# A change to a kernel

A Trainium2 kernel in raw Bass. Each change is traced through the code before it is run; then its result is given, and at the end why.

## The inputs

From the reference program:

~~~python
D_MODEL = 1024
BATCH = 1
SEQ = 256
DEPTH = 2
D_MIX = D_MODEL
D_FF = 2816
NSA_HEADS = 8
NSA_KV_GROUPS = 2
NSA_HEAD_DIM = 64
NSA_GROUP_SIZE = NSA_HEADS // NSA_KV_GROUPS
NSA_OUT = NSA_HEADS * NSA_HEAD_DIM
NSA_KV_DIM = NSA_KV_GROUPS * NSA_HEAD_DIM
CMP_BLOCK = 32
CMP_STRIDE = 16
SLC_BLOCK = 64
SLC_TOPK = 8
WINDOW = 512
Q_BLOCK = 128
POOL_WINDOWS = (2, 4, 8, 16)
POOL_GROUPS = 4
POOL_GROUP_DIM = 64
POOL_DIM = POOL_GROUPS * POOL_GROUP_DIM
GLA_HEADS = 4
GLA_KEY_DIM = 32
GLA_VAL_DIM = 64
GLA_GATE_RANK = 16
GLA_TAU = 16.0
GLA_CHUNK = 64
GLA_QK = GLA_HEADS * GLA_KEY_DIM
GLA_OUT = GLA_HEADS * GLA_VAL_DIM
IN_SPLITS = (NSA_OUT, NSA_KV_DIM, NSA_KV_DIM, NSA_KV_DIM, NSA_KV_DIM, NSA_KV_DIM, NSA_KV_DIM,
             3 * NSA_HEADS, POOL_DIM, GLA_QK, GLA_QK, GLA_OUT, GLA_GATE_RANK, GLA_OUT)
D_IN = NSA_OUT + 6 * NSA_KV_DIM + 3 * NSA_HEADS + POOL_DIM + 2 * GLA_QK + 2 * GLA_OUT + GLA_GATE_RANK
ALPHA = (2.0 * DEPTH) ** 0.25
LN_EPS = 1e-5
def setup_inputs(seed=0):
    out = dict(first_inputs(seed))
    for name, value in second_inputs(seed + 1).items():
        if name != "x":
            out[name + "_2"] = value
    return out
def setup_inputs(seed=0):
    import zlib
    import numpy as np
    out = dict(_drawn_inputs(seed))
    spreads = {}
    factors = {'gla_ba': 4.08, 'gla_norm_g': 3.192}
    for name, (base, spread) in spreads.items():
        noise = np.random.default_rng([zlib.crc32(name.encode()), seed]).standard_normal(out[name].shape)
        drawn = base * np.exp(spread * noise) if base else spread * noise
        out[name] = __import__('jax').numpy.asarray(drawn.astype(out[name].dtype))
    for name, factor in factors.items():
        out[name] = (out[name] * factor).astype(out[name].dtype)
    return out
~~~

## The kernel

This version passes the check below. Parts that the changes do not touch are left out, as marked.

~~~python
from contextlib import ExitStack
import math
import concourse.bass as bass
from concourse import mybir
F32 = mybir.dt.float32
F32R = mybir.dt.float32r
BF16 = mybir.dt.bfloat16
ALU = mybir.AluOpType
ACT = mybir.ActivationFunctionType
AX = mybir.AxisListType
P = 128
D = 1024
KT = D // P
SEQ = 256
TT = SEQ // P
# ... lines 16 to 19 left out
RMS_EPS = 1e-6
# ... lines 21 to 24 left out
CW = 256
# ... lines 26 to 36 left out
        self.sem, self.per = ctx.enter_context(nc.semaphore(name)), per
    def count(self, turn, k):
        assert 0 <= k < self.per
        return turn * self.per + k + 1
class Chain:
    def __init__(self, eng, sem):
        self.eng, self.sem, self.n = eng, sem, 0
    def mark(self, ins):
        self.n += 1
        ins.then_inc(self.sem, 1)
        return self.n
    def wait(self, n=None):
        self.eng.wait_ge(self.sem, self.n if n is None else n)
    def link(self, ins):
        self.mark(ins)
        self.wait()
# ... lines 53 to 173 left out
def two_block_model(nc, w, out, upto="all", debug=None, stop_after=None):
# ... lines 175 to 184 left out
    def sb(name, shape, dt=F32):
        return ctx.enter_context(nc.sbuf_tensor(name, shape, dt))
    def signal(name, per):
        return Signal(ctx, nc, name, per)
    def semaphore(name):
# ... lines 190 to 194 left out
    aT_hi = sb("aT_hi", [P, KT, SEQ], F32R)
    aT_lo = sb("aT_lo", [P, KT, SEQ], F32R)
# ... lines 197 to 199 left out
    NW = 10
    ws = [sb(f"ws{k}", [P, 2048]) for k in range(NW)]
    consts = sb("consts", [P, N_CONST])
    zrow = sb("zrow", [1, 512], BF16)
    ones = sb("ones", [P, 1])
    small = sb("small", [P, 640])
    ps = ctx.enter_context(nc.psum_tensor("ps", [P, 8, 512], F32))
    c_at = {name: slice(a, b) for name, (a, b) in CONST_AT.items()}
    ident = consts[:, c_at["ident"]]
# ... lines 209 to 226 left out
    turned = signal("turned_by_pe", 2 * TT)
    aT_hi_set = signal("aT_hi_set", 2 * TT)
    aT_lo_set = signal("aT_lo_set", 2 * TT)
    act_chain = semaphore("act_chain")
    dve_chain = semaphore("dve_chain")
# ... lines 232 to 255 left out
    def load_chunk(sp, n):
        if n >= RAW:
            sp.wait_ge(lo_ready, n - RAW + 1)
        for piece in plan[n]:
            if piece[0] == "half":
                _, g, r, src = piece
                dst = raw[64 * g:64 * g + 64, n % RAW, r * D:(r + 1) * D]
            else:
                dst, src = slot_view(raw, n, piece), piece[3]
# ... lines 265 to 278 left out
    def product(pe, dst, l_hi, l_lo, r_hi, r_lo, start, stop):
# ... lines 280 to 284 left out
    def features_product(pe, n, bank, turn=0, tiles=2, xpass=None):
# ... lines 286 to 294 left out
    def tokens_product(pe, n, bank, width=CW):
# ... lines 296 to 344 left out
        features_product(pe, n0, 4, xpass=xpass)
# ... lines 346 to 385 left out
    def hidden_vector(dve, n, hid, buf, bank, gate, turn=0, step=0, war=True):
# ... lines 387 to 414 left out
    def ffn_sync(sp, l, j):
# ... lines 416 to 420 left out
        with sp.Fori(0, (FF_STEPS - 1) // 2) as it:
            for b in range(2):
                n = n0 + 2 + 3 * b
                for q, m in ((0, wg), (1, wu)):
                    wait_slot(sp, n + q, it)
                    src = m[:, bass.ds((1 + b) * CW + it * (2 * CW), CW)].rearrange("(k p) c -> p k c", p=P)
                    sp.dma_start(slot_view(raw, n + q, plan[n + q][0]), src).then_inc(raw_landed[(n + q) % RAW], 16)
                wait_slot(sp, n + 2, it)
                src = wd[bass.ds(b * CW + it * (2 * CW), CW), :].rearrange("(r p) c -> p r c", p=P)
# ... lines 430 to 436 left out
        features_product(pe, n0, 4, xpass=xpass)
# ... lines 438 to 489 left out
    def mlp_sync(sp, i):
# ... lines 491 to 493 left out
        with sp.Fori(0, (MLP_STEPS - 1) // 3) as it:
            for b in range(3):
                n = n0 + 1 + 2 * b
                wait_slot(sp, n, it)
                src = w1[:, bass.ds((1 + b) * CW + it * (3 * CW), CW)].rearrange("(k p) c -> p k c", p=P)
                sp.dma_start(slot_view(raw, n, plan[n][0]), src).then_inc(raw_landed[n % RAW], 16)
                wait_slot(sp, n + 1, it)
                src = w2[bass.ds(b * CW + it * (3 * CW), CW), :].rearrange("(r p) c -> p r c", p=P)
                sp.dma_start(slot_view(raw, n + 1, plan[n + 1][0]), src).then_inc(raw_landed[(n + 1) % RAW], 16)
        load_chunk(sp, n0 + 2 * MLP_STEPS - 1)
    def turn_tensor(pe, xpass, src, ready, scaled=False):
# ... lines 505 to 531 stand in the diff
    stats = small[:, 0:24].rearrange("p (t a b) -> p t a b", a=2, b=6)
    mv = small[:, 24:28].rearrange("p (t a) -> p t a", a=2)
    ve = small[:, 28:30]
    rstd = small[:, 30:32]
    mhalf = small[:, 34:66]
    eps_d = small[:, 32:33]
    def norm_vector(dve, q, scale, n_last):
        ch = Chain(dve, dve_chain)
        ch.n = dve_steps[0]
        for t in range(TT):
# ... lines 542 to 546 left out
            ch.wait(m)
            ch.link(nc.vector.bn_aggr(mv[:, t, :], stats[:, t, :, :].rearrange("p a b -> p (a b)")))
            nc.vector.tensor_scalar(ve[:, t:t + 1], mv[:, t, 1:2], LN_EPS / ALPHA ** 2, None, ALU.add).then_inc(ln_var.sem, 1)
# ... lines 550 to 729 left out
            nc.tensor.matmul(ps[:, 4, s], la[:, s], consts[:, c_at["upto"]], start=True, stop=True)
            last = nc.tensor.matmul(ps[:, 4, SEQ + t * P:SEQ + (t + 1) * P], consts[:, c_at["after"]], la[:, s],
                                    start=True, stop=True)
# ... lines 733 to 837 left out
        ch = Chain(act, act_chain)
        ch.n = act_steps[0]
        act.wait_ge(la_pre.sem, la_pre.count(l, 0))
        ch.link(nc.scalar.activation(absz, ps[:, 3, 0:SEQ], ACT.Abs))
        ch.link(nc.scalar.activation(absz, absz, ACT.Exp, scale=-1.0))
# ... lines 843 to 880 left out
    def mix_vector(dve, l):
        n0 = start["mix", l]
        ch = Chain(dve, dve_chain)
        ch.n = dve_steps[0]
        for m in range(11):
# ... lines 886 to 888 left out
            if m in (2, 3):
# ... lines 890 to 892 left out
                for r in range(2):
                    rows = slice(64 * r, 64 * r + 64)
                    src = window_view(ps[rows, m, :], r)
# ... lines 896 to 974 left out
        def peaks(e):
# ... lines 976 to 980 left out
            src = [ps[:, b0, 0:P], ps[:, b0, P:384], ps[:, b0 + 1, 0:P], ps[:, b0 + 1, P:384],
# ... lines 982 to 1022 left out
    M = ws[9].rearrange("p (t c) -> p t c", c=D)
    junk = ws[1].rearrange("p (t c) -> p t c", c=D)
    pre_g = ws[7][:, 0:D]
    diag = ws[7][:, D:D + 2 * P].rearrange("p (t s) -> p t s", t=TT)
# ... lines 1027 to 1044 left out
    def prenorm_scalar(act, q):
        for t in range(TT):
            wait_x(act, q, t)
            nc.scalar.activation(junk[:, t, :], x[:, t, :], ACT.Square, accum_out=ss2[:, t:t + 1]).then_inc(pre_sq.sem, 1)
# ... lines 1049 to 1052 left out
        nc.vector.scalar_tensor_tensor(out=H[:, t, :], in0=x[:, t, :], scalar=ROOT_D, in1=pre_g, op0=ALU.mult, op1=ALU.mult)
    def token_factors(dve, q, t):
        dve.wait_ge(pre_rs.sem, pre_rs.count(q, t))
# ... lines 1056 to 1062 stand in the diff
    def prenorm_pool(pool, q):
        for t in range(TT):
            pool.wait_ge(pre_sq.sem, pre_sq.count(q, t))
            nc.gpsimd.tensor_tensor(ve2[:, t:t + 1], ss2[:, t:t + 1], eps_d, ALU.add).then_inc(pool_chain, 1)
            pool_steps[0] += 1
            pool.wait_ge(pool_chain, pool_steps[0])
            nc.gpsimd.tensor_tensor(rs2[:, t:t + 1], ve2[:, t:t + 1], mhalf[:, 0:1], ALU.pow).then_inc(pre_rs.sem, 1)
# ... lines 1070 to 1077 left out
        ch = Chain(dve, dve_chain)
        ch.n = dve_steps[0]
# ... lines 1080 to 1106 left out
    def addnorm_pool(pool, a):
        if a:
            pool.wait_ge(add_done.sem, add_done.count(a - 1, TT - 1))
        pool.dma_start(gb[:, 1, :], w["norm_g_2"][a // 2, 1 + 2 * (a % 2):2 + 2 * (a % 2), :].to_broadcast([P, D])).then_inc(add_gain.sem, 16)
        if a + 1 < 2 * DEPTH_2:
            load_pre_gain(pool, a + 1)
        for t in range(TT):
            pool.wait_ge(add_var.sem, add_var.count(a, t))
            nc.gpsimd.tensor_tensor(rs3[:, t:t + 1], ve3[:, t:t + 1], mhalf[:, 0:1], ALU.pow).then_inc(add_rs.sem, 1)
    add_last = []
    for i in range(DEPTH_2):
        add_last += [start["out", i] + 3, start["mlp", i] + 2 * MLP_STEPS - 1]
# ... lines 1119 to 1160 stand in the diff
    def loader(pool):
        def load(dst, src):
            pool.dma_start(dst, src).then_inc(m_landed, 16)
# ... lines 1164 to 1170 left out
    def mixer_tensor(pe, i, xpass, xpass_out):
        wait_turned(pe, xpass)
# ... lines 1173 to 1175 left out
        ch = Chain(act, act_chain)
        ch.n = act_steps[0]
# ... lines 1178 to 1181 left out
        ch = Chain(dve, dve_chain)
        ch.n = dve_steps[0]
# ... lines 1184 to 1189 left out
    og = ws[5].rearrange("p (t c) -> p t c", c=D)
# ... lines 1191 to 1208 left out
    taken = signal("values_taken", HN)
# ... lines 1210 to 1214 left out
    def mlstm_tensor(pe, i):
# ... lines 1216 to 1238 left out
        def scores(h):
# ... lines 1240 to 1245 left out
            for t in range(TT):
                last = nc.tensor.matmul(ps[:, 2 + b, t * P:(t + 1) * P], cgate[:, t, h:h + 1].to_broadcast([P, P]),
                                        ident, start=True, stop=True)
# ... lines 1249 to 1275 left out
    def mlstm_scalar(act, i, ch):
# ... lines 1277 to 1280 left out
        for m in range(1, 13):
            split_high(act, n0 + m + 3)
            b = (m - 1) % 4
            if m <= 4:
                act.wait_ge(weights_used, n0 + m + 1)
                dst = cols(0, 512 * (m - 1), 512 * m)
                nc.scalar.copy(dst, ps[:, b, :]).then_inc(ml_act.sem, 1)
            elif m >= 9:
                act.wait_ge(weights_used, n0 + m + 1)
                c = slice(CW * (m - 9), CW * (m - 8))
                nc.scalar.activation(og[:, :, c], ps[:, b, :].rearrange("p (t c) -> p t c", t=TT), ACT.Tanh, scale=0.5).then_inc(ml_act.sem, 1)
# ... lines 1292 to 1295 left out
        def copies(h):
# ... lines 1297 to 1299 left out
            nc.scalar.copy(head_turned(h), ps[:, 4 + h % 2, 0:384]).then_inc(pT_act.sem, 1)
        for h in range(HN + 1):
            if h < HN:
                st, E = ml_st[:, h % 2, :], cols(6, 1024 * (h % 2) + 512, 1024 * (h % 2) + 896)
                act.wait_ge(peaked.sem, peaked.count(2, h))
                nc.scalar.activation(E[:, 0:P], E[:, 0:P], ACT.Exp, bias=st[:, 2:3])
                nc.scalar.activation(E[:, P:384], E[:, P:384], ACT.Exp, bias=st[:, 3:4])
# ... lines 1307 to 1312 stand in the diff
        wait_params(dve, i)
        dve.wait_ge(weights_used, n0 + 1)
        nc.vector.tensor_tensor(raw_g[:], ps[:, 7, :].rearrange("p (t c) -> p t c", t=TT)[:, :, 0:16],
                                gate_b.unsqueeze(1).to_broadcast([P, TT, 16]), ALU.add).then_inc(ml_pre.sem, 1)
# ... lines 1317 to 1329 left out
        nc.vector.scalar_tensor_tensor(out=lnf[:], in0=raw_g[:, :, 8:16], scalar=0.0, in1=absf[:], op0=ALU.min,
                                       op1=ALU.subtract).then_inc(ml_lf.sem, 1)
# ... lines 1332 to 1347 left out
        def weights(h):
# ... lines 1349 to 1355 left out
            nc.vector.tensor_tensor_reduce(out=Pw[:, P:384], in0=ps[:, b, P:384], in1=E[:, P:384], scale=0.125, scalar=0.0,
                                           op0=ALU.mult, op1=ALU.add, accum_out=st[:, 7:8]).then_inc(weighed.sem, 1)
# ... lines 1358 to 1362 left out
        def scaled(h):
            st, b = ml_st[:, h % 2, :], h % 2
            dve.wait_ge(summed.sem, summed.count(2, h))
            ch.mark(nc.vector.tensor_scalar(M4[:, 0, h, :], ps[:, 6 + b, 0:P], st[:, 10:11], None, ALU.mult))
            nc.vector.tensor_scalar(M4[:, 1, h, :], ps[:, 6 + b, P:SEQ], st[:, 11:12], None, ALU.mult).then_inc(taken.sem, 1)
        for h in range(HN + 1):
            if h < HN:
                peaks(h)
# ... lines 1371 to 1378 stand in the diff
    kT8 = ws[2].rearrange("p (f s) -> p f s", s=SEQ)
    rope = param[:, 0:2 * ROT].rearrange("p (t a c) -> p t a c", t=TT, a=2)
    lam_p = param[:, 32:288]
    df_gain = param[:, 288:416]
# ... lines 1383 to 1386 left out
    LAMBDA_INIT = 0.8 - 0.6 * math.exp(-0.3 * 2)
# ... lines 1388 to 1400 left out
    df_gain_landed = semaphore("diff_gain_landed")
# ... lines 1402 to 1407 left out
        for v, src in ((0, ws[1]), (1, ws[3])):
# ... lines 1409 to 1434 left out
    def diff_scalar(act, i, ch):
# ... lines 1436 to 1451 left out
        for h in range(HN + 1):
# ... lines 1453 to 1459 left out
            if h:
                act.wait_ge(p_turned.sem, p_turned.count(3, h - 1))
                if h >= 3:
                    act.wait_ge(summed.sem, summed.count(3, h - 3))
# ... lines 1464 to 1469 stand in the diff
        wait_params(dve, i)
        ch.link(nc.vector.tensor_tensor_reduce(out=rt[:, 7, 0, :, :].rearrange("p h c -> p (h c)")[:, 0:64], in0=lam_p[:, 0:64],
                                               in1=lam_p[:, 64:128], scale=1.0, scalar=0.0, op0=ALU.mult, op1=ALU.add,
# ... lines 1473 to 1476 left out
        def rotate(v, tok):
# ... lines 1478 to 1484 left out
            ch.wait()
# ... lines 1486 to 1500 left out
        def peaks(h):
# ... lines 1502 to 1509 left out
            ch.wait()
            nc.vector.tensor_scalar(st[:, 4:8], st[:, 0:4], -0.125, None, ALU.mult).then_inc(peaked.sem, 1)
        def weights(h):
# ... lines 1513 to 1516 left out
            for t in range(TT):
                ch.mark(nc.vector.tensor_scalar(E[:, DIFF_PART[2 + t]], E[:, DIFF_PART[2 + t]], st[:, 14 + t:15 + t], None, ALU.mult))
            ch.wait()
            for t in range(TT):
                last = nc.vector.scalar_tensor_tensor(out=E[:, DIFF_PART[t]], in0=E[:, DIFF_PART[t]], scalar=st[:, 12 + t:13 + t],
                                                      in1=E[:, DIFF_PART[2 + t]], op0=ALU.mult, op1=ALU.add)
# ... lines 1523 to 1535 stand in the diff
    g_kbT = ws[8].rearrange("p (f s) -> p f s", s=SEQ)
    def by_head(k):
        return ws[k].rearrange("p (t h v) -> p t h v", t=TT, v=P)
    g_kb, g_k, g_v, g_z, g_dec, g_A, g_Y, g_T, g_TT = (by_head(k) for k in (2, 3, 4, 5, 6, 7, 1, 8, 9))
    g_value, g_kcdT, g_S2 = by_head(1), by_head(7), ws[8].rearrange("p (r c) -> p r c", r=2)
    g_Sd = ws[2][:, 0:D]
    levels = param[:, 0:LEVELS * P].rearrange("p (v s) -> p v s", s=P)
    g_gain = param[:, 768:896]
    conv_rows = param[0:96, 896:1024]
    conv_w = small[:, 488:584].rearrange("p (j f) -> p j f", j=4)
    a_log, dt_b = small[:, 584:592], small[:, 592:600]
    th = lambda k: small[:, 272 + 16 * k:288 + 16 * k].rearrange("p (t h) -> p t h", h=HN)
    g_g, g_ln, g_beta, g_gc, g_eg, g_es, g_brk, g_rkes = (th(k) for k in range(8))
# ... lines 1549 to 1554 stand in the diff
    gd_tap0, gd_conv, gd_silu = gp("first_tap", 12), gp("convolved", 12), gp("activated", 12)
# ... lines 1556 to 1562 stand in the diff
    gd_kbe, gd_kst = gp("beta_k_decayed", 4), gp("state_keys", 4)
    inv_y, inv_ys, inv_z, inv_t = (gp("inverse_right", 4 * LEVELS), gp("inverse_right_set", 4 * LEVELS),
                                   gp("inverse_both", 4 * LEVELS), gp("inverse_set", 4 * LEVELS))
    gd_val, gd_vals, gd_kcd, gd_kcds = gp("values", 4), gp("values_set", 4), gp("state_reads", 4), gp("state_reads_set", 4)
    gd_p1, gd_vn, gd_p2, gd_S = gp("read_of_state", 3), gp("new_values", 3), gp("state_gain", 3), gp("state", 3)
    gd_o1, gd_o1t, gd_o2, gd_o2t = gp("state_output", 3), gp("state_output_taken", 3), gp("chunk_output", 2), gp("chunk_output_taken", 2)
    UNITS = [(t, half) for t in range(TT) for half in range(2)]
    def gdn_pool(pool, i):
        j = i // 3
        load = loader(pool)
        load(levels[:], w["const_levels"].rearrange("p (v s) -> p v s", s=P))
        load(conv_rows, w["gdn_conv_2"][j].rearrange("j (f c) -> (j f) c", c=P))
# ... lines 1575 to 1583 stand in the diff
        tokens_product(pe, n0, 3, GDN_AB)
        nc.tensor.transpose(ps[:, 7, 0:96], conv_rows, ident[0:96, 0:96]).then_inc(gd_cwT.sem, 1)
        upto, after = consts[:, c_at["upto"]], consts[:, c_at["after"]]
        for m in range(1, 17):
# ... lines 1588 to 1593 stand in the diff
                tokens_product(pe, n0 + m, (m - 1) % 3)
            if m == 3:
                pe.wait_ge(gd_g.sem, gd_g.count(j, 0))
# ... lines 1597 to 1606 left out
                for u, (t, half) in enumerate(UNITS):
                    for q in range(4):
                        h = 4 * half + q
# ... lines 1610 to 1651 stand in the diff
                h = 4 * half + q
                last = nc.tensor.matmul(ps[:, u, q * P:(q + 1) * P], g_kT[:, h, s], g_qT[:, h, s], start=True, stop=True)
            last.then_inc(gd_at.sem, 1)
# ... lines 1655 to 1674 left out
        for u, (t, half) in enumerate(UNITS):
# ... lines 1676 to 1718 left out
    def gdn_scalar(act, i, ch):
# ... lines 1720 to 1733 left out
        for m in range(1, 17):
# ... lines 1735 to 1737 left out
            if m <= 12:
                for a in range(2):
                    f = 2 * (m - 1) + a
                    last = nc.scalar.activation(conv_dst(m)[:, a, :], ps[:, b, a * SEQ:(a + 1) * SEQ], ACT.Copy,
                                                scale=conv_w[:, 3, f:f + 1])
                last.then_inc(gd_tap0.sem, 1)
            else:
                c = slice(2 * (m - 13), 2 * (m - 12))
                nc.scalar.activation(g_z[:, :, c, :], ps[:, b, :].rearrange("p (t h v) -> p t h v", t=TT, v=P), ACT.Silu).then_inc(gd_z.sem, 1)
            if 2 <= m <= 13:
                activate(m - 1)
            if m == 4:
                act.wait_ge(gd_sums.sem, gd_sums.count(j, 0))
                for k, (dst, c) in enumerate(((g_eg, 0), (g_es, 16))):
                    nc.scalar.activation(dst[:], ps[:, 3, c:c + 16].rearrange("p (t h) -> p t h", h=HN), ACT.Exp).then_inc(gd_sexp.sem, 1)
                nc.scalar.activation(g_el[:], ps[:, 3, 32:64].rearrange("p (c h) -> p c h", h=HN), ACT.Exp).then_inc(gd_sexp.sem, 1)
                for u, (t, half) in enumerate(UNITS):
                    act.wait_ge(gd_D.sem, gd_D.count(j, u))
                    d = g_dec[:, t, 4 * half:4 * half + 4, :]
                    nc.scalar.activation(d, d, ACT.Exp).then_inc(gd_Dexp.sem, 1)
            if m in (6, 10):
# ... lines 1759 to 1779 stand in the diff
        nc.vector.tensor_tensor(g_g[:], ps[:, 3, :].rearrange("p (t c) -> p t c", t=TT)[:, :, 0:8],
                                dt_b.unsqueeze(1).to_broadcast([P, TT, HN]), ALU.add).then_inc(gd_u.sem, 1)
        dve.wait_ge(gd_cwT.sem, gd_cwT.count(j, 0))
        nc.vector.tensor_copy(conv_w[:], ps[:, 7, 0:96].rearrange("p (j f) -> p j f", j=4)).then_inc(gd_cw.sem, 1)
        dve.wait_ge(gd_lnset.sem, gd_lnset.count(j, 0))
        ch.link(nc.vector.scalar_tensor_tensor(out=g_g[:], in0=g_g[:], scalar=0.0, in1=g_ln[:], op0=ALU.max, op1=ALU.add))
# ... lines 1786 to 1790 left out
        for m in range(1, 17):
            split_low(dve, n0 + m + 3)
            b = (m - 1) % 3
            if m <= 12:
                dve.wait_ge(gd_tap0.sem, gd_tap0.count(j, m - 1))
                for s in range(1, 4):
# ... lines 1797 to 1802 left out
                    if s < 3:
                        ch.wait()
                last.then_inc(gd_conv.sem, 1)
            if m == 4:
                dve.wait_ge(gd_sexp.sem, gd_sexp.count(j, 2))
                ch.link(nc.vector.tensor_copy(g_gc[:], ps[:, 3, 0:16].rearrange("p (t h) -> p t h", h=HN)))
                for u, (t, half) in enumerate(UNITS):
                    dve.wait_ge(gd_rows.sem, gd_rows.count(j, u))
                    for q in range(4):
                        h = 4 * half + q
# ... lines 1813 to 1845 stand in the diff
            dve.wait_ge(gd_a.sem, gd_a.count(j, u))
            nc.vector.tensor_tensor(g_A[:, t, hs, :], ps[:, 4 + u, :].rearrange("p (h v) -> p h v", v=P), g_dec[:, t, hs, :],
                                    ALU.mult).then_inc(gd_as.sem, 1)
        for u, (t, half) in enumerate(UNITS):
            hs = slice(4 * half, 4 * half + 4)
# ... lines 1851 to 1856 left out
        for v in range(LEVELS):
            for u, (t, half) in enumerate(UNITS):
                hs = slice(4 * half, 4 * half + 4)
# ... lines 1860 to 1862 left out
                if v == 0:
                    nc.vector.tensor_tensor(g_kb[:, t, hs, :], g_kb[:, t, hs, :], four(g_eg[:, t, hs]), ALU.mult).then_inc(gd_kbe.sem, 1)
                    nc.vector.tensor_tensor(g_k[:, t, hs, :], g_k[:, t, hs, :], four(g_rkes[:, t, hs]), ALU.mult).then_inc(gd_kst.sem, 1)
            for u, (t, half) in enumerate(UNITS):
                hs = slice(4 * half, 4 * half + 4)
# ... lines 1868 to 1871 left out
                if 0 < v < LEVELS - 1:
                    ch.mark(nc.vector.tensor_tensor(g_T[:, t, hs, :], g_T[:, t, hs, :], ps[:, u, :].rearrange("p (h v) -> p h v", v=P),
                                                    ALU.subtract))
                nc.vector.tensor_tensor(g_TT[:, t, hs, :], g_TT[:, t, hs, :] if v else bc(ident),
# ... lines 1876 to 1881 stand in the diff
            nc.vector.tensor_copy(g_kcdT[:, t, hs, :], ps[:, 4 + u, :].rearrange("p (h v) -> p h v", v=P)).then_inc(gd_kcds.sem, 1)
        dve.wait_ge(gd_kcds.sem, gd_kcds.count(j, 3))
        ch.mark(nc.vector.memset(M[0:64, 0, :], 0.0))
        pair = lambda b, r=slice(0, P): ps[r, b:b + 2, :].rearrange("p b c -> p (b c)")
        dve.wait_ge(gd_sexp.sem, gd_sexp.count(j, 2))
        for c in range(4):
            t, r = c // 2, slice(64 * (c % 2), 64 * (c % 2) + 64)
            val = g_value[r, t, :, :].rearrange("p h v -> p (h v)")
            if c:
# ... lines 1891 to 1893 left out
                nc.vector.tensor_tensor(val, val, pair(0, r), ALU.subtract).then_inc(gd_vn.sem, 1)
# ... lines 1895 to 1898 left out
            if c < 3:
                dve.wait_ge(gd_p2.sem, gd_p2.count(j, c))
                if c:
                    ch.wait(m)
                    nc.vector.tensor_tensor(g_S2[:, (c + 1) % 2, :], g_Sd, pair(4), ALU.add).then_inc(gd_S.sem, 1)
# ... lines 1904 to 1906 left out
            if c:
                dve.wait_ge(gd_o1.sem, gd_o1.count(j, c - 1))
                nc.vector.tensor_tensor(M4[r, t, :, :], pair(2, r).rearrange("p (h v) -> p h v", v=P),
                                        eight(g_eg[r, t, :], 64), ALU.mult).then_inc(gd_o1t.sem, 1)
            if c % 2:
                dve.wait_ge(gd_o2.sem, gd_o2.count(j, t))
# ... lines 1913 to 1920 stand in the diff
            for j in range(2):
                if j == 1:
# ... lines 1923 to 1963 left out
    def _(sp):
# ... lines 1965 to 1983 left out
    def _(pool):
# ... lines 1985 to 2000 left out
    def _(act):
# ... lines 2002 to 2024 left out
    def _(dve):
# ... lines 2026 to 2030 left out
        for st in ST:
            if st[0] == "ffn":
                ffn_vector(dve, st[1], st[2])
            elif st[0] == "norm":
                scale, n_last = st[3]
# ... lines 2036 to 2052 left out
    def _(pe):
# ... lines 2054 to 2094 left out
~~~

## The check

Each version is built for the chip and then run in the instruction-level simulator with its race detector on. The run must end, and the outputs must be finite and agree with the reference within bounds. A version can fail by a data race, a semaphore race, a deadlock, NaN or inf, wrong values, a read of memory that it has not written, or a refusal by the build. The simulator fills memory that was never written with NaN and refuses most reads of bytes that still belong to an earlier tile. The race detector takes semaphore waits and drains, with what follows from them, as order. Queue order serves between TensorE's matmuls and transposes, except in the row-tile case below; on another engine it does not order a compute instruction's write after an earlier compute instruction's read, whatever the distance. It also counts as data races, when nothing orders them, two engines on one PSUM bank and 32-partition quadrant, reads included; two matmuls from different row tiles of one tiling mode into one bank and quadrant; and two Pool instructions in which different Q7 cores both read or both write the same 16 partitions, the cores being counted from each operand's start partition. A wait on an engine's compute instruction covers its earlier compute instructions. Most reads of SBUF or PSUM bytes last written under another tensor's name are refused, padding included.

## Change 1, to the kernel above

~~~diff
--- before.py
+++ after.py
@@ -505,27 +505,28 @@
         for t in range(TT):
             ready(pe, t)
             for half in range(2):
-                for q in range(4):
-                    k = 4 * half + q
-                    o, tile = ps[:, 4 + 2 * t + half, q * P:(q + 1) * P], src[:, t, k * P:(k + 1) * P]
-                    if scaled:
-                        last = nc.tensor.matmul(o, tile, diag[:, t, :], start=True, stop=True)
-                    else:
-                        last = nc.tensor.transpose(o, tile, ident)
-                last.then_inc(turned.sem, 1)
-    def turn_scalar(act, xpass):
-        for t in range(TT):
-            for half in range(2):
-                act.wait_ge(turned.sem, turned.count(xpass, 2 * t + half))
-                nc.scalar.copy(aT_hi[:, 4 * half:4 * half + 4, t * P:(t + 1) * P],
-                               ps[:, 4 + 2 * t + half, :].rearrange("p (q c) -> p q c", c=P)).then_inc(aT_hi_set.sem, 1)
-    def turn_vector(dve, xpass):
-        for t in range(TT):
-            for half in range(2):
-                dve.wait_ge(aT_hi_set.sem, aT_hi_set.count(xpass, 2 * t + half))
-                s = (slice(None), slice(4 * half, 4 * half + 4), slice(t * P, (t + 1) * P))
-                nc.vector.tensor_tensor(aT_lo[s], ps[:, 4 + 2 * t + half, :].rearrange("p (q c) -> p q c", c=P),
-                                        aT_hi[s].bitcast(F32), ALU.subtract).then_inc(aT_lo_set.sem, 1)
+                turn_bank(pe, src, t, half, scaled)
+    def turn_bank(pe, src, t, half, scaled=False):
+        for q in range(4):
+            k = 4 * half + q
+            o, tile = ps[:, 4 + 2 * t + half, q * P:(q + 1) * P], src[:, t, k * P:(k + 1) * P]
+            if scaled:
+                last = nc.tensor.matmul(o, tile, diag[:, t, :], start=True, stop=True)
+            else:
+                last = nc.tensor.transpose(o, tile, ident)
+        last.then_inc(turned.sem, 1)
+    BY_TILE = [(t, half) for t in range(TT) for half in range(2)]
+    def turn_scalar(act, xpass, order=BY_TILE):
+        for e, (t, half) in enumerate(order):
+            act.wait_ge(turned.sem, turned.count(xpass, e))
+            nc.scalar.copy(aT_hi[:, 4 * half:4 * half + 4, t * P:(t + 1) * P],
+                           ps[:, 4 + 2 * t + half, :].rearrange("p (q c) -> p q c", c=P)).then_inc(aT_hi_set.sem, 1)
+    def turn_vector(dve, xpass, order=BY_TILE):
+        for e, (t, half) in enumerate(order):
+            dve.wait_ge(aT_hi_set.sem, aT_hi_set.count(xpass, e))
+            s = (slice(None), slice(4 * half, 4 * half + 4), slice(t * P, (t + 1) * P))
+            nc.vector.tensor_tensor(aT_lo[s], ps[:, 4 + 2 * t + half, :].rearrange("p (q c) -> p q c", c=P),
+                                    aT_hi[s].bitcast(F32), ALU.subtract).then_inc(aT_lo_set.sem, 1)
     def wait_turned(pe, xpass):
         pe.wait_ge(aT_lo_set.sem, aT_lo_set.count(xpass, 2 * TT - 1))
     Z = ws[2].rearrange("p (t c) -> p t c", c=D)
@@ -1056,7 +1057,7 @@
         nc.vector.tensor_scalar(diag[:, t, :], ident, rs2[:, t:t + 1], None, ALU.mult).then_inc(pre_done.sem, 1)
     def load_pre_gain(pool, q):
         if q % 2:
-            pool.wait_ge(out_set.sem, out_set.count(q // 2, TT - 1))
+            pool.wait_ge(out_set.sem, out_set.count(q // 2, 1))
         elif q:
             pool.wait_ge(pre_done.sem, pre_done.count(q - 1, TT - 1))
         pool.dma_start(pre_g, w["norm_g_2"][q // 2, 2 * (q % 2):2 * (q % 2) + 1, :].to_broadcast([P, D])).then_inc(pre_gain.sem, 16)
@@ -1119,42 +1120,58 @@
     HN = 8
     param = gb[:, 0, :]
     m_landed = semaphore("mixer_parameters_landed")
-    out_ss = signal("mixer_head_squares", 1)
-    out_rs = signal("mixer_head_rsqrt", 1)
-    out_set = signal("mixer_output_set", TT)
-    ss_h, rs_h = small[:, 240:256], small[:, 256:272]
+    out_sq = signal("mixer_output_squares", 2)
+    out_ss = signal("mixer_head_squares", 2)
+    out_rs = signal("mixer_head_rsqrt", 2)
+    out_set = signal("mixer_output_set", 2)
     M4 = ws[9].rearrange("p (t h v) -> p t h v", t=TT, v=P)
-    def head_norm_vector(dve, i, ch, factors):
-        sqs = ws[8].rearrange("p (h v) -> p h v", v=P)
-        flat = ws[9].rearrange("p (h v) -> p h v", v=P)
-        ch.link(nc.vector.tensor_tensor(sqs, flat, flat, ALU.mult))
-        ch.link(nc.vector.tensor_reduce(ss_h, sqs, AX.X, ALU.add))
-        nc.vector.tensor_scalar(ss_h, ss_h, 1.0 / P, RMS_EPS, ALU.mult, ALU.add).then_inc(out_ss.sem, 1)
-        for fac in factors:
-            ch.link(nc.vector.tensor_tensor(M4, M4, fac, ALU.mult))
-        dve.wait_ge(out_rs.sem, out_rs.count(i, 0))
-        for t in range(TT):
-            nc.vector.tensor_tensor(M4[:, t, :, :], M4[:, t, :, :],
-                                    rs_h[:, HN * t:HN * (t + 1)].unsqueeze(2).to_broadcast([P, HN, P]),
-                                    ALU.mult).then_inc(out_set.sem, 1)
+    head_ss, head_rs = (small[:, c:c + 16].rearrange("p (g c) -> p g c", g=2) for c in (240, 256))
+    def output_group(i, g):
+        if i % 3 == 0:
+            return M4[:, g, :, :].unsqueeze(1), *(s.rearrange("p (t h v) -> p t h v", t=1, v=P)
+                                                  for s in (ws[4][:, 0:D], ws[2][:, D:2 * D]))
+        return M4[:, :, 4 * g:4 * g + 4, :], *(s.rearrange("p (t h v) -> p t h v", t=TT, v=P)
+                                               for s in (ws[8][:, 0:D], ws[8][:, D:2 * D]))
+    def head_norm_scalar(act, i, g):
+        part, squares, _ = output_group(i, g)
+        nc.scalar.activation(squares, part, ACT.Square).then_inc(out_sq.sem, 1)
+    def head_norm_vector(dve, i, ch, g, factor, scale=None):
+        part, squares, product = output_group(i, g)
+        ss, n = head_ss[:, g, :], ch.mark(nc.vector.tensor_tensor(product, part, factor, ALU.mult))
+        dve.wait_ge(out_sq.sem, out_sq.count(i, g))
+        ch.link(nc.vector.tensor_reduce(ss.rearrange("p (t h) -> p t h", t=part.shape[1]), squares, AX.X, ALU.add))
+        if scale is not None:
+            ch.link(nc.vector.tensor_tensor(ss, ss, scale, ALU.mult))
+        nc.vector.tensor_scalar(ss, ss, 1.0 / P, RMS_EPS, ALU.mult, ALU.add).then_inc(out_ss.sem, 1)
+        dve.wait_ge(out_rs.sem, out_rs.count(i, g))
+        ch.wait(n)
+        rs = head_rs[:, g, :].rearrange("p (t h) -> p t h", t=part.shape[1])
+        nc.vector.tensor_tensor(part, product, rs.unsqueeze(3).to_broadcast(list(part.shape)), ALU.mult).then_inc(out_set.sem, 1)
     def head_norm_pool(pool, i):
-        pool.wait_ge(out_ss.sem, out_ss.count(i, 0))
-        nc.gpsimd.tensor_tensor(rs_h, ss_h, mhalf[:, 0:16], ALU.pow).then_inc(out_rs.sem, 1)
+        for g in range(2):
+            pool.wait_ge(out_ss.sem, out_ss.count(i, g))
+            nc.gpsimd.tensor_tensor(head_rs[:, g, :], head_ss[:, g, :], mhalf[:, 0:8], ALU.pow).then_inc(out_rs.sem, 1)
+    def out_order(i):
+        return [(t, half) for t in range(TT) for half in range(2)] if i % 3 == 0 else [(t, half) for half in range(2) for t in range(TT)]
     def out_tensor(pe, i, xpass):
-        turn_tensor(pe, xpass, M, lambda pe, t: pe.wait_ge(out_set.sem, out_set.count(i, t)))
+        by_tile = i % 3 == 0
+        for e, (t, half) in enumerate(out_order(i)):
+            if e % 2 == 0:
+                pe.wait_ge(out_set.sem, out_set.count(i, e // 2))
+            turn_bank(pe, M, t, half)
         open_accumulators(pe)
         pair = lambda t, r: t[:, 2 * r:2 * r + 2, :].rearrange("p k s -> p (k s)")
-        first, second = (lambda k=k: pe.wait_ge(aT_lo_set.sem, aT_lo_set.count(xpass, k)) for k in (2, 3))
+        first, second = (lambda k=k: pe.wait_ge(aT_lo_set.sem, aT_lo_set.count(xpass, k)) for k in ((2 if by_tile else 1), 3))
         first()
         for r in range(2):
             rows_product(pe, start["out", i] + r, pair(aT_hi, r), pair(aT_lo, r))
         last_rows(pe, [(start["out", i] + r, pair(aT_hi, r), pair(aT_lo, r), second) for r in (2, 3)], 3 * DEPTH + 2 * i)
     def out_scalar(act, i, xpass):
-        turn_scalar(act, xpass)
+        turn_scalar(act, xpass, out_order(i))
         for r in range(2):
             split_high(act, start["out", i] + r + 3)
     def out_vector(dve, i, xpass):
-        turn_vector(dve, xpass)
+        turn_vector(dve, xpass, out_order(i))
         for r in range(2):
             split_low(dve, start["out", i] + r + 3)
     loads_before = [0, 5, 8, 11]
@@ -1307,6 +1324,9 @@
                 nc.scalar.activation(st[:, 4:6], st[:, 4:6], ACT.Exp).then_inc(exped.sem, 1)
             if h:
                 copies(h - 1)
+            if h in (5, 8):
+                act.wait_ge(taken.sem, taken.count(0, 3 if h == 5 else 7))
+                head_norm_scalar(act, i, h // 8)
     def mlstm_vector(dve, i, ch):
         n0 = start["in", i]
         split_low(dve, n0 + 3)
@@ -1371,8 +1391,10 @@
                 weights(h)
             if h:
                 scaled(h - 1)
-        dve.wait_ge(taken.sem, taken.count(0, HN - 1))
-        head_norm_vector(dve, i, ch, [og.rearrange("p t (h v) -> p t h v", v=P)])
+            if h in (5, 8):
+                g = h // 8
+                dve.wait_ge(taken.sem, taken.count(0, 4 * g + 3))
+                head_norm_vector(dve, i, ch, g, og.rearrange("p t (h v) -> p t h v", v=P)[:, :, 4 * g:4 * g + 4, :])
     q_tok = ws[1].rearrange("p (t h c) -> p t h c", t=TT, c=64)
     k_tok = ws[3].rearrange("p (t h c) -> p t h c", t=TT, c=64)
     qT8 = ws[0].rearrange("p (f s) -> p f s", s=SEQ)
@@ -1464,6 +1486,9 @@
                 nc.scalar.copy(head_turned(h - 1), ps[:, 4 + (h - 1) % 2, 0:384]).then_inc(pT_act.sem, 1)
                 act.wait_ge(summed.sem, summed.count(3, h - 1))
                 nc.scalar.copy(M4[:, :, h - 1, :], ps[:, 6 + (h - 1) % 2, 0:SEQ].rearrange("p (t v) -> p t v", t=TT)).then_inc(taken.sem, 1)
+            if h in (4, 8):
+                act.wait_ge(taken.sem, taken.count(1, h - 1))
+                head_norm_scalar(act, i, h // 8)
     DIFF_PART = [slice(0, P), slice(P, 384), slice(384, 512), slice(512, 768)]
     def diff_vector(dve, i, ch):
         n0 = start["in", i]
@@ -1523,13 +1548,15 @@
                 if t == 0:
                     ch.mark(last)
             last.then_inc(weighed.sem, 1)
+        dve.wait_ge(df_gain_landed, 16)
+        ch.link(nc.vector.tensor_scalar(df_gain, df_gain, 1.0 - LAMBDA_INIT, None, ALU.mult))
         for h in range(HN):
             peaks(h)
             weights(h)
-        dve.wait_ge(df_gain_landed, 16)
-        ch.link(nc.vector.tensor_scalar(df_gain, df_gain, 1.0 - LAMBDA_INIT, None, ALU.mult))
-        dve.wait_ge(taken.sem, taken.count(1, HN - 1))
-        head_norm_vector(dve, i, ch, [df_gain.unsqueeze(1).unsqueeze(1).to_broadcast([P, TT, HN, P])])
+            if h in (5, 7):
+                g = h // 7
+                dve.wait_ge(taken.sem, taken.count(1, 4 * g + 3))
+                head_norm_vector(dve, i, ch, g, df_gain.unsqueeze(1).unsqueeze(1).to_broadcast([P, TT, 4, P]))
     g_qT = ws[0].rearrange("p (f s) -> p f s", s=SEQ)
     g_kT = ws[1].rearrange("p (f s) -> p f s", s=SEQ)
     g_vT = ws[9].rearrange("p (f s) -> p f s", s=SEQ)
@@ -1549,6 +1576,7 @@
     g_el = small[:, 400:432].rearrange("p (c h) -> p c h", h=HN)
     g_r = small[:, 432:464].rearrange("p (a t h) -> p a t h", a=2, h=HN)
     g_ea = small[:, 464:472]
+    g_rq2 = small[:, 472:488].rearrange("p (t h) -> p t h", h=HN)
     gp = lambda name, per: signal("gdn_" + name, per)
     gd_cwT, gd_cw = gp("taps_turned", 1), gp("taps_set", 1)
     gd_u, gd_lnset, gd_tb, gd_g = gp("decay_input", 1), gp("decay_logs", 1), gp("beta_tanh", 1), gp("log_decay", 1)
@@ -1556,7 +1584,7 @@
     gd_z = gp("output_gate", 4)
     gd_sums, gd_sexp, gd_rows, gd_D, gd_Dexp, gd_dec = (gp("chunk_sums", 1), gp("chunk_exps", 3), gp("sum_rows", 4),
                                                         gp("differences", 4), gp("decays", 4), gp("decays_masked", 4))
-    gd_sq, gd_ss, gd_ssx, gd_r = gp("squares", 2), gp("square_sums", 1), gp("square_sums_set", 1), gp("norms", 1)
+    gd_sq, gd_ss, gd_ssx, gd_r = gp("squares", 2), gp("square_sums", 2), gp("square_sums_set", 2), gp("norms", 2)
     gd_kt, gd_kc, gd_vt, gd_vc = gp("k_turned", 4), gp("k_copied", 4), gp("v_turned", 4), gp("v_scaled", 4)
     gd_kb, gd_kbt, gd_kbc = gp("beta_k", 4), gp("beta_k_turned", 4), gp("beta_k_copied", 4)
     gd_a, gd_as, gd_at, gd_ats = gp("a_product", 4), gp("a_set", 4), gp("attn_product", 4), gp("attn_set", 4)
@@ -1575,9 +1603,10 @@
         load(g_gain, w["gdn_norm_g_2"][j:j + 1, :].to_broadcast([P, P]))
         load(a_log, w["gdn_a_log_2"][j:j + 1, :].to_broadcast([P, HN]))
         load(dt_b, w["gdn_dt_bias_2"][j:j + 1, :].to_broadcast([P, HN]))
-        pool.wait_ge(gd_ssx.sem, gd_ssx.count(j, 0))
-        flat = small[:, 432:464]
-        nc.gpsimd.tensor_tensor(flat, flat, mhalf[:, 0:32], ALU.pow).then_inc(gd_r.sem, 1)
+        for a in range(2):
+            pool.wait_ge(gd_ssx.sem, gd_ssx.count(j, a))
+            flat = small[:, 432 + 16 * a:448 + 16 * a]
+            nc.gpsimd.tensor_tensor(flat, flat, mhalf[:, 0:16], ALU.pow).then_inc(gd_r.sem, 1)
     def gdn_tensor(pe, i):
         j, n0 = i // 3, start["in", i]
         wait_params(pe, i)
@@ -1588,6 +1617,37 @@
             if m >= 4:
                 s, e = (gd_conv, m - 4) if m - 3 <= 12 else (gd_z, m - 16)
                 pe.wait_ge(s.sem, s.count(j, e))
+            if m in (8, 12):
+                a, sqT = (0, g_kbT) if m == 8 else (1, ws[7].rearrange("p (f s) -> p f s", s=SEQ))
+                pe.wait_ge(gd_sq.sem, gd_sq.count(j, a))
+                pe.wait_ge(gd_D.sem, gd_D.count(j, 3))
+                if a:
+                    pe.wait_ge(gd_ssx.sem, gd_ssx.count(j, 0))
+                for t in range(TT):
+                    for h in range(HN):
+                        e = 64 + 16 * a + 8 * t + h
+                        last = nc.tensor.matmul(ps[:, 3, e:e + 1], sqT[:, h, t * P:(t + 1) * P], ones[:], start=True, stop=True)
+                last.then_inc(gd_ss.sem, 1)
+            if m == 12:
+                for u, (t, half) in enumerate(UNITS):
+                    for q in range(4):
+                        last = nc.tensor.transpose(ps[:, 4 + u, q * P:(q + 1) * P], g_kT[:, 4 * half + q, t * P:(t + 1) * P], ident)
+                    last.then_inc(gd_kt.sem, 1)
+            if m == 15:
+                pe.wait_ge(gd_silu.sem, gd_silu.count(j, 11))
+                for u, (t, half) in enumerate(UNITS):
+                    pe.wait_ge(gd_kc.sem, gd_kc.count(j, u))
+                    for q in range(4):
+                        last = nc.tensor.transpose(ps[:, 4 + u, q * P:(q + 1) * P], g_vT[:, 4 * half + q, t * P:(t + 1) * P], ident)
+                    last.then_inc(gd_vt.sem, 1)
+            if m == 16:
+                pe.wait_ge(gd_kb.sem, gd_kb.count(j, 3))
+                pe.wait_ge(gd_vc.sem, gd_vc.count(j, 3))
+                for b in range(4):
+                    for a in range(2):
+                        for t in range(TT):
+                            last = nc.tensor.transpose(ps[:, 4 + b, a * SEQ + t * P:a * SEQ + (t + 1) * P], g_kb[:, t, 2 * b + a, :], ident)
+                    last.then_inc(gd_kbt.sem, 1)
             if m <= 12:
                 features_product(pe, n0 + m, (m - 1) % 3)
             else:
@@ -1610,42 +1670,14 @@
                         last = nc.tensor.matmul(ps[:, 4 + u, q * P:(q + 1) * P], g_g[:, t, h:h + 1].to_broadcast([P, P]), upto,
                                                 start=True, stop=True)
                     last.then_inc(gd_rows.sem, 1)
-            if m == 13:
-                pe.wait_ge(gd_sq.sem, gd_sq.count(j, 1))
-                pe.wait_ge(gd_sexp.sem, gd_sexp.count(j, 2))
-                for a, sqT in ((0, g_kbT), (1, ws[7].rearrange("p (f s) -> p f s", s=SEQ))):
-                    for t in range(TT):
-                        for h in range(HN):
-                            e = 64 + 16 * a + 8 * t + h
-                            last = nc.tensor.matmul(ps[:, 3, e:e + 1], sqT[:, h, t * P:(t + 1) * P], ones[:], start=True, stop=True)
-                last.then_inc(gd_ss.sem, 1)
-                for u, (t, half) in enumerate(UNITS):
-                    pe.wait_ge(gd_D.sem, gd_D.count(j, u))
-                    for q in range(4):
-                        last = nc.tensor.transpose(ps[:, 4 + u, q * P:(q + 1) * P], g_kT[:, 4 * half + q, t * P:(t + 1) * P], ident)
-                    last.then_inc(gd_kt.sem, 1)
-        for u, (t, half) in enumerate(UNITS):
-            pe.wait_ge(gd_kc.sem, gd_kc.count(j, u))
-            if u == 0:
-                pe.wait_ge(gd_silu.sem, gd_silu.count(j, 11))
-            for q in range(4):
-                last = nc.tensor.transpose(ps[:, 4 + u, q * P:(q + 1) * P], g_vT[:, 4 * half + q, t * P:(t + 1) * P], ident)
-            last.then_inc(gd_vt.sem, 1)
-        pe.wait_ge(gd_kb.sem, gd_kb.count(j, 3))
-        pe.wait_ge(gd_z.sem, gd_z.count(j, 3))
-        for b in range(4):
-            for a in range(2):
-                for t in range(TT):
-                    last = nc.tensor.transpose(ps[:, b, a * SEQ + t * P:a * SEQ + (t + 1) * P], g_kb[:, t, 2 * b + a, :], ident)
-            last.then_inc(gd_kbt.sem, 1)
         pe.wait_ge(gd_kbc.sem, gd_kbc.count(j, 3))
         for u, (t, half) in enumerate(UNITS):
-            pe.wait_ge(gd_vc.sem, gd_vc.count(j, u))
             s = slice(t * P, (t + 1) * P)
             for q in range(4):
                 h = 4 * half + q
                 last = nc.tensor.matmul(ps[:, 4 + u, q * P:(q + 1) * P], g_kT[:, h, s], g_kbT[:, h, s], start=True, stop=True)
             last.then_inc(gd_a.sem, 1)
+        pe.wait_ge(gd_z.sem, gd_z.count(j, 3))
         for u, (t, half) in enumerate(UNITS):
             s = slice(t * P, (t + 1) * P)
             for q in range(4):
@@ -1759,21 +1791,26 @@
                 src, dst = ((ws[0], ws[8]), (ws[1], ws[7]))[m == 10]
                 act.wait_ge(gd_silu.sem, gd_silu.count(j, 3 if m == 6 else 7))
                 nc.scalar.activation(dst[:], src[:], ACT.Square).then_inc(gd_sq.sem, 1)
-        for u, (t, half) in enumerate(UNITS):
-            act.wait_ge(gd_kt.sem, gd_kt.count(j, u))
-            nc.scalar.copy(g_k[:, t, 4 * half:4 * half + 4, :], ps[:, 4 + u, :].rearrange("p (h v) -> p h v", v=P)).then_inc(gd_kc.sem, 1)
-        act.wait_ge(gd_ss.sem, gd_ss.count(j, 0))
-        for b in range(4):
-            act.wait_ge(gd_kbt.sem, gd_kbt.count(j, b))
-            nc.scalar.copy(g_kbT[:, 2 * b:2 * b + 2, :], ps[:, b, :].rearrange("p (a s) -> p a s", a=2)).then_inc(gd_kbc.sem, 1)
+            if m == 12:
+                for u, (t, half) in enumerate(UNITS):
+                    act.wait_ge(gd_kt.sem, gd_kt.count(j, u))
+                    nc.scalar.copy(g_k[:, t, 4 * half:4 * half + 4, :], ps[:, 4 + u, :].rearrange("p (h v) -> p h v", v=P)).then_inc(gd_kc.sem, 1)
+            if m == 15:
+                for b in range(4):
+                    act.wait_ge(gd_kbt.sem, gd_kbt.count(j, b))
+                    nc.scalar.copy(g_kbT[:, 2 * b:2 * b + 2, :], ps[:, 4 + b, :].rearrange("p (a s) -> p a s", a=2)).then_inc(gd_kbc.sem, 1)
         for u, (t, half) in enumerate(UNITS):
             act.wait_ge(gd_val.sem, gd_val.count(j, u))
             nc.scalar.copy(g_value[:, t, 4 * half:4 * half + 4, :], ps[:, u, :].rearrange("p (h v) -> p h v", v=P)).then_inc(gd_vals.sem, 1)
+        for t in range(TT):
+            act.wait_ge(gd_o2t.sem, gd_o2t.count(j, t))
+            head_norm_scalar(act, i, t)
     def gdn_vector(dve, i, ch):
         j, n0 = i // 3, start["in", i]
         upto = consts[:, c_at["upto"]]
         four = lambda s: s.unsqueeze(2).to_broadcast([P, 4, P])
         eight = lambda s, n=P: s.unsqueeze(2).to_broadcast([n, HN, P])
+        rq, rk = g_r[:, 0, :, :], g_r[:, 1, :, :]
         split_low(dve, n0 + 3)
         wait_params(dve, i)
         dve.wait_ge(weights_used, n0 + 1)
@@ -1813,33 +1850,35 @@
                         last = nc.vector.tensor_scalar(g_dec[:, t, h, :], ps[:, 4 + u, q * P:(q + 1) * P], g_gc[:, t, h:h + 1],
                                                        0.0, ALU.subtract, ALU.min)
                     last.then_inc(gd_D.sem, 1)
-        dve.wait_ge(gd_ss.sem, gd_ss.count(j, 0))
-        nc.vector.tensor_scalar(small[:, 432:464], ps[:, 3, 64:96], RMS_EPS, None, ALU.add).then_inc(gd_ssx.sem, 1)
-        dve.wait_ge(gd_z.sem, gd_z.count(j, 3))
-        ch.mark(nc.vector.tensor_tensor(g_z[:], g_z[:], g_gain.unsqueeze(1).unsqueeze(1).to_broadcast([P, TT, HN, P]), ALU.mult))
-        for u, (t, half) in enumerate(UNITS):
-            hs = slice(4 * half, 4 * half + 4)
-            dve.wait_ge(gd_vt.sem, gd_vt.count(j, u))
-            nc.vector.tensor_tensor(g_v[:, t, hs, :], ps[:, 4 + u, :].rearrange("p (h v) -> p h v", v=P), four(g_beta[:, t, hs]),
-                                    ALU.mult).then_inc(gd_vc.sem, 1)
-        dve.wait_ge(gd_r.sem, gd_r.count(j, 0))
-        rq, rk = g_r[:, 0, :, :], g_r[:, 1, :, :]
-        ch.mark(nc.vector.tensor_scalar(rq, rq, float(P) ** -0.5, None, ALU.mult))
-        ch.mark(nc.vector.tensor_tensor(g_brk[:], g_beta[:], rk, ALU.mult))
-        dve.wait_ge(gd_sexp.sem, gd_sexp.count(j, 1))
-        ch.mark(nc.vector.tensor_tensor(g_rkes[:], g_es[:], rk, ALU.mult))
-        ch.wait()
-        for u, (t, half) in enumerate(UNITS):
-            hs = slice(4 * half, 4 * half + 4)
-            dve.wait_ge(gd_kc.sem, gd_kc.count(j, u))
-            nc.vector.tensor_tensor(g_kb[:, t, hs, :], g_k[:, t, hs, :], four(g_brk[:, t, hs]), ALU.mult).then_inc(gd_kb.sem, 1)
-        for u, (t, half) in enumerate(UNITS):
-            dve.wait_ge(gd_Dexp.sem, gd_Dexp.count(j, u))
-            for q in range(4):
-                h = 4 * half + q
-                last = nc.vector.scalar_tensor_tensor(out=g_dec[:, t, h, :], in0=g_dec[:, t, h, :], scalar=rk[:, t, h:h + 1],
-                                                      in1=upto, op0=ALU.mult, op1=ALU.mult)
-            last.then_inc(gd_dec.sem, 1)
+            if m in (8, 12):
+                a = m // 12
+                dve.wait_ge(gd_ss.sem, gd_ss.count(j, a))
+                nc.vector.tensor_scalar(small[:, 432 + 16 * a:448 + 16 * a], ps[:, 3, 64 + 16 * a:80 + 16 * a], RMS_EPS, None,
+                                        ALU.add).then_inc(gd_ssx.sem, 1)
+            if m == 13:
+                dve.wait_ge(gd_r.sem, gd_r.count(j, 1))
+                ch.mark(nc.vector.tensor_scalar(rq, rq, float(P) ** -0.5, None, ALU.mult))
+                ch.mark(nc.vector.tensor_tensor(g_brk[:], g_beta[:], rk, ALU.mult))
+                ch.mark(nc.vector.tensor_tensor(g_rkes[:], g_es[:], rk, ALU.mult))
+                ch.wait()
+                for u, (t, half) in enumerate(UNITS):
+                    hs = slice(4 * half, 4 * half + 4)
+                    dve.wait_ge(gd_kc.sem, gd_kc.count(j, u))
+                    nc.vector.tensor_tensor(g_kb[:, t, hs, :], g_k[:, t, hs, :], four(g_brk[:, t, hs]), ALU.mult).then_inc(gd_kb.sem, 1)
+            if m == 14:
+                for u, (t, half) in enumerate(UNITS):
+                    hs = slice(4 * half, 4 * half + 4)
+                    dve.wait_ge(gd_vt.sem, gd_vt.count(j, u))
+                    nc.vector.tensor_tensor(g_v[:, t, hs, :], ps[:, 4 + u, :].rearrange("p (h v) -> p h v", v=P), four(g_beta[:, t, hs]),
+                                            ALU.mult).then_inc(gd_vc.sem, 1)
+            if m == 15:
+                for u, (t, half) in enumerate(UNITS):
+                    dve.wait_ge(gd_Dexp.sem, gd_Dexp.count(j, u))
+                    for q in range(4):
+                        h = 4 * half + q
+                        last = nc.vector.scalar_tensor_tensor(out=g_dec[:, t, h, :], in0=g_dec[:, t, h, :], scalar=rk[:, t, h:h + 1],
+                                                              in1=upto, op0=ALU.mult, op1=ALU.mult)
+                    last.then_inc(gd_dec.sem, 1)
         for u, (t, half) in enumerate(UNITS):
             hs = slice(4 * half, 4 * half + 4)
             dve.wait_ge(gd_dec.sem, gd_dec.count(j, u))
@@ -1876,6 +1915,15 @@
                                         ps[:, 4 + u, :].rearrange("p (h v) -> p h v", v=P), ALU.subtract).then_inc(inv_t.sem, 1)
                 if v < LEVELS - 1:
                     dve.wait_ge(inv_t.sem, inv_t.count(j, 4 * v + u))
+            if 1 <= v <= 4:
+                t, f = (v - 1) % 2, g_z[:, (v - 1) % 2, :, :]
+                if v == 1:
+                    dve.wait_ge(gd_z.sem, gd_z.count(j, 3))
+                if v == 3:
+                    ch.wait()
+                nc.vector.tensor_tensor(f, f, g_gain.unsqueeze(1).to_broadcast([P, HN, P]) if v < 3 else eight(rq[:, t, :]),
+                                        ALU.mult).then_inc(dve_chain, 1)
+                ch.n += 1
         for u, (t, half) in enumerate(UNITS):
             hs = slice(4 * half, 4 * half + 4)
             dve.wait_ge(gd_kcd.sem, gd_kcd.count(j, u))
@@ -1913,8 +1961,8 @@
                 dve.wait_ge(gd_o1t.sem, gd_o1t.count(j, c - 1))
                 nc.vector.tensor_tensor(M[:, t, :], M[:, t, :], pair(6), ALU.add).then_inc(gd_o2t.sem, 1)
                 dve.wait_ge(gd_o2t.sem, gd_o2t.count(j, t))
-                ch.link(nc.vector.tensor_tensor(M4[:, t, :, :], M4[:, t, :, :], eight(rq[:, t, :]), ALU.mult))
-        head_norm_vector(dve, i, ch, [g_z])
+                ch.mark(nc.vector.tensor_tensor(g_rq2[:, t, :], rq[:, t, :], rq[:, t, :], ALU.mult))
+                head_norm_vector(dve, i, ch, t, g_z[:, t, :, :], g_rq2[:, t, :])
     def order_of_stages(upto):
         st, xp, q = [], 0, 0
         for l in range(DEPTH):
~~~

### Trace

1. The hunks, in order.
   - `turn_bank` is split out of `turn_tensor`; `turn_scalar` and `turn_vector` take an `order`. Banks 4–7; `turned`, `aT_hi_set`, `aT_lo_set`.
   - `load_pre_gain` waits for `out_set` count 1.
   - Head norm is split in two groups. New `out_sq`; Square on ScalarE; scratch in ws[8], or in ws[4] and ws[2] for i % 3 == 0. `out_order` is new.
   - mLSTM: group norms at h = 5 and 8 on both engines.
   - Diff: ScalarE at h = 4 and 8, VectorE at h = 5 and 7; the `df_gain` scaling moves earlier.
   - GDN: `g_rq2` at small 472:488; `gd_ss`, `gd_ssx`, `gd_r` per 2. Sums go to m = 8 and 12, k transposes to m = 12, v to m = 15, kb to m = 16 in banks 4–7.
   - GDN gate factors move into the inverse levels; the norm runs per tile.

2. Turn order. For i % 3 == 0 the order is (0,0),(0,1),(1,0),(1,1), with `out_set` counts 0 and 1 before e = 0 and 2. Otherwise it is (0,0),(1,0),(0,1),(1,1). Group g covers heads 4g..4g+3, which are columns 512g..512g+511 of both tiles, and half g reads k = 4g..4g+3. The match is exact. `first` waits for event 1 in the second case: aT blocks 0–3 of both tiles are set. `pair(aT, r)` for r = 0, 1 reads blocks 0..3. By tile, event 2 gives (1,0), also enough. Both close.

3. Can the turn overwrite banks 4–7 while they are read? In mLSTM, group 0 is set at h = 5, but `out_tensor` follows all of `mlstm_tensor` in PE order. Banks 4 and 5 were last read by `copies`, banks 6 and 7 by `scaled`. The first turn waits `out_set(i, 0)`, which VectorE issues at h = 5, before `scaled(5..7)`. Events 0 and 1 write banks 4 and 6 for tiles 0 and 1, half 0. Bank 6 is `ps[:, 6 + b, ...]`, b = h % 2, read by `scaled(6)` on VectorE at h = 7. Formerly the wait for `out_set` covered all of these; now it covers only the work before h = 5's end. What else orders PE's write of bank 6 after `scaled(6)`?

4. The previous code waited `out_set(i, t)`, issued after all heads. The new wait for event 0 is `out_set.count(i, 0)` = 2i + 1. In `out_tensor` the sequence is: wait count 0, `turn_bank(0,0)` → bank 4, `turn_bank(1,0)` → bank 4 + 2 = 6, then wait count 1. The PE has by then issued the last heads' output product into bank 6 + 7 % 2 = 7 and, for head 6, into bank 6. After the `summed` mark of head 6, VectorE reads bank 6 at `scaled(6)`, in iteration h = 7, following `weights(7)`. `weights(7)` precedes `scaled(6)` in program order and releases the transposes of head 7 through `weighed`. PE then waits `pT_act` for the copies of head 7 before its last product, head 7.

5. ScalarE's `copies(7)` sits at iteration h = 8. Its visible inner waits are left out (1297–1299). PE's head 7 product needs `pT_act` for head 7, which needs PE's transposes after `weighed(7)`. None of that follows from `scaled(6)` finishing: `scaled(6)` comes after `weights(7)` on VectorE. So on the printed lines, PE could reach `turn_bank(1,0)` with only `weighed(7)` known, unless the recurrence waits. Does any other product of PE come after `scaled(6)`? The last products of `mlstm_tensor` are in left-out lines 1249–1275. A bank is reused at distance two: head 7 in bank 7 needs `taken(5)`. No head 8 exists to need `taken(6)`.

6. Does `taken` need to reach 7 some other way before event 0? ScalarE's `act.wait_ge(taken.sem, taken.count(0, 7))` comes at h = 8, then `turn_scalar`; PE's event 1 depends on none of that, as it waits only `out_set`. Banks 4 and 5: `copies(7)` reads bank 4 + 1 = 5, and `copies(6)` bank 4. PE's head 7 product waits for `pT_act(7)`, which covers `copies(6)`, so bank 4 closes. Bank 6 does not close by the printed waits.

7. Timing on bank 6: PE's route from `weighed(7)` is a set of transposes, a ScalarE copy of 384 columns, head 7's product, then four transposes into bank 4. `scaled(6)` follows `weights(7)` on VectorE after a `summed` wait. It probably ends earlier, yet a detector that takes only waits and drains, with what follows from them, as order between two engines would still report it. The question rests on whether head 7's `summed` chain is ordered through VectorE.

8. The same test on diff. `taken` there is raised by ScalarE: the copy of head h − 1 from bank 6 + (h − 1) % 2. For head 6, `taken(6)` is raised at h = 7, before the `head_turned(7)` copy at h = 8. PE's head 7 product waits `pT_act(7)`, a later ScalarE compute instruction, and a wait on an engine's compute instruction covers its earlier compute instructions. Bank 6 therefore closes for diff. Bank 7 is turned after `out_set(i, 1)`, which follows `taken(7)`.

9. Back to mLSTM: does `pT_act(7)` cover `scaled(6)` by any link? ScalarE at h = 8 runs `copies(7)` first and the `taken` wait after it. At h = 7 it waits `peaked(7)`, raised before `weights(7)`. A wait on `taken` inside `copies` is possible only in the omitted lines. Head 7's final step is `summed.count(2, 7)`; its denominators in st[:, 10:12] come from VectorE lines 1358–1362, between `weights` and `scaled`, or from another engine. If PE does not read them, no link exists in print.

10. Scratch buffers. mLSTM and diff put squares in ws[8][:, 0:D] and products in ws[8][:, D:2D]. The old norm used ws[8] only after all heads; now group 0 writes it at h = 5 or 4. Does any head still read ws[8] then? mLSTM's E uses ws[6]; `cols` and `head_turned` placement is partly left out. The out-weights use the raw and split slots, not ws by name. Nothing printed places a live tensor in ws[8].
   GDN uses ws[4][:, 0:D] (g_v, dead after the values product) and ws[2][:, D:2D] (g_kb's second tile, dead after state reads), while g_Sd holds only ws[2][:, 0:D]. These close: `gd_o2t` follows `gd_val` and `gd_kcd` use.
   Squares of group 1 overwrite group 0's squares on ScalarE at h = 8. VectorE's reduce of group 0 precedes the `taken` it waits for (7), which is raised later on VectorE. In diff `taken` is ScalarE's own, so the reduce of group 0 at VectorE h = 5 must finish before ScalarE's h = 8 square: `weighed(7)` → `p_turned(7)` is waited at h = 8, and VectorE's h = 7 follows h = 5. Closed. In GDN, `gd_o2t(1)` follows the reduce of t = 0.

11. GDN. m = 8: PE waits `gd_sq(0)` from ScalarE m = 6, plus `gd_D(3)` from VectorE m = 4, which is past `gd_sexp(2)` and the g_gc read of bank 3. At m = 12 PE waits `gd_ssx(0)`. VectorE at m = 8 waits `gd_ss(0)`, issued before PE's product m = 8; ScalarE m = 6 needs PE m = 6 only. No cycle.
   m = 12: `gd_sq(1)` from ScalarE m = 10; the k transposes need g_kT activated (chunks 5–8, `gd_silu(7)` ahead of `gd_sq(1)`). m = 15 waits `gd_silu(11)`, made at ScalarE m = 13, with product 13 issued. m = 16 waits `gd_vc(3)` from VectorE m = 14 and `gd_kb(3)` from m = 13; ScalarE at m = 15 then waits `gd_kbt`, issued before product 16. No cycle. kbT overwrites squares in ws[8] only after `gd_ss(0)`, through `gd_kbt`.
   `g_rq2` at 472:488 sits clear of 464:472 and 488:584. In value, the product carries g_z·gain·rq and the squares are scaled by rq²: consistent with the old norm. `if v == 3: ch.wait()` covers the gain factors at v = 1, 2.
   The `g_rq2` mark is followed by `ch.link` on the reduce before use. `gd_at` into banks 0–3 comes after `gd_z(3)`, which frees product banks 0–2.

12. Weighing. The riskiest new access that print does not close is PE's bank 6 turn in mLSTM against VectorE's `scaled(6)`. It breaks the pattern that the diff mixer and GDN keep: there a later instruction of the reading engine is waited for. The step that could close it is in omitted `mlstm_tensor` or `copies` lines. The remaining accesses close. The forecast leans to a data race on a PSUM bank, with real room for a closing hidden wait.

Verdict before the run: it fails with a data race (chance of passing: 50 in 100).

### Result

The version failed with a data race.

~~~text
PsumBankConflict: PSUM bank conflict (core 0): PE WRITE(ps) and the earlier DVE READ(ps) both use PSUM bank 6, partitions 0-31, and nothing orders them: the earlier instruction is DVE instruction #1377 and engine PE is only synchronized with DVE instructions through #1372.
Prior Instruction I-5199 : DVE TensorScalarPtr out=[dt.float32@ws9_set+1792:[[2048, 128], [1, 128]]] in=[dt.float32@ps_set+3200:[[4096, 128], [1, 128]], dt.float32@small_set+379:[[640, 128], [1, 1]]] op0=AluOpType.mult reverse0=False op1=AluOpType.bypass reverse1=False apply_transpose=False is_tensor_scalar_addr=False is_scalar_tensor_tensor=False is_tensor_tensor_scan=False negate_second_output=False  update:S[values_taken]++1
Current Instruction I-13995 :  PE Matmult out=[dt.float32@ps_set+3072:[[4096, 128], [1, 128]]] in=[dt.float32@consts_set:[[800, 128], [1, 128]], dt.float32@ws9_set+1024:[[2048, 128], [1, 128]]] start_tensor_calc=True stop_tensor_calc=True is_transpose=True tile_size=(128, 128) tile_position=(0, 0) 
  Fi
~~~

## Trying a fix

Step 5 found it. DVE #1377 is `scaled(6)`, tile 1: `ps` offset 3200 (3072 + 128) into `ws9` 1792. The PE write at `ps` 3072, reading `ws9` 1024, is `turn_bank(1,0)`; PE knows DVE only through #1372. The message is cut after "Fi".

~~~diff
--- before.py
+++ after.py
@@ -1159,4 +1159,6 @@
             if e % 2 == 0:
                 pe.wait_ge(out_set.sem, out_set.count(i, e // 2))
+            if i % 3 == 1 and e == 1:
+                pe.wait_ge(taken.sem, taken.count(0, HN - 2))
             turn_bank(pe, M, t, half)
         open_accumulators(pe)
~~~

The seventh `taken` increment is on the later of the two bank 6 reads in `scaled(6)`, so the wait covers both before the write. `scaled(6)` needs only earlier PE work, so no cycle arises. That `i % 3 == 1` is the mLSTM layer is likely, from the signal turns and `LAMBDA_INIT`. Banks 4, 5 and 7 close already. The diff layer and the second GDN layer probably had not run, so a hidden fault there remains the main risk. Chance of passing: 86 in 100.

The patched version passed the check.

The pass confirms that the missing order was on bank 6; the patched version was not run on a chip. The patch cures the fault with the smallest count that covers `scaled(6)`. It gives up only the overlap of `turn_bank(1, 0)` with that read, since the turns after it already wait for `out_set.count(i, 1)`, which VectorE raises after `scaled(7)`. That `i % 3 == 1` is mLSTM was inferred from printed lines, since the lines that choose the mixer are left out, and the pass bears it out. The same wait at the end of `mlstm_tensor` would also order the write, but it would hold `turn_bank(0, 0)` as well; it was not run.

## Why change 1 failed

The check requires order between two engines on one PSUM bank and quadrant. Before the change, the first `out_set` followed every head, so it covered all `scaled` reads. The Trainium skill's PSUM page says that trn2 does not arbitrate: overlap raises `PSUM_COLLISION`, and colliding reads mostly return wrong data; an earlier write would also replace the values. A chip is exposed if the timing meets.

The trace in hindsight. The forecast leaned to a data race, and it came by the cause named. Steps 3, 4 and 5 decided it: `out_set.count(i, 0)` no longer covers `scaled(6)`, and event 1 writes bank 4 + 2 = 6. The message settles the doubt of steps 5, 9 and 12 that a left-out wait might close it. Step 7's "It probably ends earlier" is a guess that no run tested. Step 10's finding that nothing live sits in ws[8] leaned on left-out lines; the patched version keeps that scratch and passes. Step 8's closure for diff held: the patched version gives that mixer no further wait.

To carry over. When a completion signal that stood after a whole loop is split and raised partway through, list each PSUM bank and quadrant accessed behind the early signal, in the new order, and find the order, by a wait or what follows from waits, that covers the earlier reads and writes of it by another engine.
